# A change to a kernel

A Trainium2 kernel in Tile. Each change is traced through the code before it is run; then its result is given, and at the end why.

## The inputs

From the reference program:

~~~python
D_MODEL = 1024
BATCH = 1
SEQ = 128
DEPTH = 2
DEC_BATCH = 1
DEC_SEQ = 1024
PAST_LEN = 256
F32 = jnp.float32
GRID_W = 64
N_HEADS = 8
N_KV = 2
HEAD_DIM = 64
Q_GROUP = N_HEADS // N_KV
ATT_WIDTH = N_HEADS * HEAD_DIM
KV_WIDTH = N_KV * HEAD_DIM
ROPE_AXIS_DIM = HEAD_DIM // 2
ROPE_THETA = 10000.0
Q_BLOCK = 128
SC_WIDTH = D_MODEL - ATT_WIDTH
CONV_WIDTH = 3
C_HEADS = 8
C_DK = D_MODEL // C_HEADS
C_DV = D_MODEL // C_HEADS
C_WIDTH = C_HEADS * C_DK
CHUNK = 32
D_FF = 2816
N_ATTN_LAYERS = (DEPTH + 1) // 2
N_REC_LAYERS = DEPTH // 2
EVEN_IN_WIDTH = ATT_WIDTH + 2 * KV_WIDTH + 3 * SC_WIDTH
EVEN_SPLITS = (ATT_WIDTH, ATT_WIDTH + KV_WIDTH, ATT_WIDTH + 2 * KV_WIDTH,
               ATT_WIDTH + 2 * KV_WIDTH + SC_WIDTH, ATT_WIDTH + 2 * KV_WIDTH + 2 * SC_WIDTH)
ALPHA = (2 * DEPTH) ** 0.25
BETA = (8 * DEPTH) ** -0.25
EPS = 1e-6
kernel_name = 'hybrid_diffusion_prefix_trunk_step'
_drawn_inputs = setup_inputs
def setup_inputs(seed: int = 0) -> dict:
    key = jax.random.key(seed)
    ks = jax.random.split(key, 25)
    def nrm(idx, shape, scale):
        return jax.random.normal(ks[idx], shape, F32) * scale
    d_in = D_MODEL ** -0.5
    return {
        'x_prompt': nrm(0, (BATCH, SEQ, D_MODEL), 1.0),
        'x_sample': nrm(1, (DEC_BATCH, DEC_SEQ, D_MODEL), 1.0),
        'cache_k': nrm(2, (DEC_BATCH, N_ATTN_LAYERS, PAST_LEN, N_KV, HEAD_DIM), 1.0),
        'cache_v': nrm(3, (DEC_BATCH, N_ATTN_LAYERS, PAST_LEN, N_KV, HEAD_DIM), 1.0),
        'state_hgrn': nrm(4, (DEC_BATCH, N_REC_LAYERS, 2, C_HEADS, C_DK, C_DV), 0.5),
        'c': nrm(5, (DEC_BATCH, D_MODEL), 1.0),
        'c_ctx': nrm(6, (D_MODEL,), 1.0),
        'w_mod': nrm(7, (DEPTH, D_MODEL, 6 * D_MODEL), 0.5 * d_in),
        'b_mod': nrm(8, (DEPTH, 6 * D_MODEL), 0.02),
        'ln1_g': 1.0 + nrm(9, (DEPTH, D_MODEL), 0.02),
        'ln1_b': nrm(10, (DEPTH, D_MODEL), 0.02),
        'ln2_g': 1.0 + nrm(11, (DEPTH, D_MODEL), 0.02),
        'ln2_b': nrm(12, (DEPTH, D_MODEL), 0.02),
        'attn_w_in': nrm(13, (N_ATTN_LAYERS, D_MODEL, EVEN_IN_WIDTH), d_in),
        'attn_q_gain': 1.0 + nrm(14, (N_ATTN_LAYERS, HEAD_DIM), 0.02),
        'attn_k_gain': 1.0 + nrm(15, (N_ATTN_LAYERS, HEAD_DIM), 0.02),
        'sconv_w': nrm(16, (N_ATTN_LAYERS, CONV_WIDTH, SC_WIDTH), CONV_WIDTH ** -0.5),
        'attn_w_out': nrm(17, (N_ATTN_LAYERS, ATT_WIDTH + SC_WIDTH, D_MODEL), (ATT_WIDTH + SC_WIDTH) ** -0.5 * BETA),
        'hgrn_w_in': nrm(18, (N_REC_LAYERS, D_MODEL, 5 * C_WIDTH), d_in),
        'hgrn_lb_logits': nrm(19, (DEPTH, 2, C_WIDTH), 0.5),
        'hgrn_norm_g': 1.0 + nrm(20, (N_REC_LAYERS, C_DV), 0.02),
        'hgrn_w_out': nrm(21, (N_REC_LAYERS, C_WIDTH, D_MODEL), C_WIDTH ** -0.5 * BETA),
        'ffn_w_up': nrm(22, (DEPTH, D_MODEL, 2 * D_FF), d_in),
        'ffn_conv_w': nrm(23, (DEPTH, CONV_WIDTH, 2 * D_FF), CONV_WIDTH ** -0.5),
        'ffn_w_down': nrm(24, (DEPTH, D_FF, D_MODEL), D_FF ** -0.5 * BETA),
    }
def setup_inputs(seed=0):
    import zlib
    import numpy as np
    out = dict(_drawn_inputs(seed))
    spreads = {}
    factors = {'cache_k': 8.0,
     'cache_v': 8.0,
     'state_hgrn': 8.0,
     'attn_q_gain': 8.0,
     'attn_k_gain': 9.023,
     'hgrn_norm_g': 48.764}
    for name, (base, spread) in spreads.items():
        noise = np.random.default_rng([zlib.crc32(name.encode()), seed]).standard_normal(out[name].shape)
        drawn = base * np.exp(spread * noise) if base else spread * noise
        out[name] = jnp.asarray(drawn.astype(out[name].dtype))
    for name, factor in factors.items():
        out[name] = (out[name] * factor).astype(out[name].dtype)
    return out
~~~

## The kernel

This version passes the check below. Parts that the changes do not touch are left out, as marked.

~~~python
from contextlib import ExitStack
import numpy as np
import concourse.bass as bass
import concourse.tile as tile
from concourse import mybir
from concourse.masks import make_identity
F32 = mybir.dt.float32
F32R = mybir.dt.float32r
U8 = mybir.dt.uint8
I32 = mybir.dt.int32
AF = mybir.ActivationFunctionType
ALU = mybir.AluOpType
ET = mybir.EngineType
AX = mybir.AxisListType
PSUM = bass.MemoryType.PSUM
P = 128
D = 1024
KT = 8
NT = 9
NTOK = 1152
# ... lines 21 to 27 left out
PW = 1160
IW = 388
OW = 386
# ... lines 31 to 39 left out
    [(1, 384, 386, 384)],
    [(1, 768, 770, 384)],
]
FGROUPS = [[0, 1], [2, 3, 4, 5], [6, 7, 8, 9], [10, 11, 12, 13], [14, 15, 16, 17], [18, 19, 20, 21]]
def r32(ap):
    return ap.bitcast(F32)
def oidx(t):
    return 0 if t == 0 else 129 + 128 * (t - 1)
def hsegs(c, padded):
# ... lines 49 to 54 stand in the diff
    def __init__(self, halves):
        self.halves = halves
    def ks(self, k, kk, c0, n):
        return self.halves[k // 4][:, k % 4:k % 4 + kk, c0:c0 + n]
    def k(self, k, c0, n):
        return self.halves[k // 4][:, k % 4, c0:c0 + n]
def build(tc, ins, outs, consts):
    nc = tc.nc
    ctx = ExitStack()
    mm = nc.tensor.matmul
    cst = ctx.enter_context(tc.tile_pool(name="cst", reuse_waits="tile", bufs=1))
    wp = ctx.enter_context(tc.tile_pool(name="wp", reuse_waits="tile", bufs=1))
    hp = ctx.enter_context(tc.tile_pool(name="hp", reuse_waits="tile", bufs=1))
    def mm3(ps, l, r, start, stop):
        mm(ps, l[0], r[0], start=start, stop=False)
        mm(ps, l[0], r[1], start=False, stop=False)
        mm(ps, l[1], r[0], start=False, stop=stop)
    def wload(src, a, b):
# ... lines 73 to 77 left out
        nc.scalar.activation(hi[:, :n], raw[:, :n], AF.Copy)
# ... lines 79 to 81 left out
    def wcols(w, c0, n=P):
        return w[:, c0:c0 + n].rearrange("(k p) f -> p k f", p=P)
    def zero_pads(t, cols=((0, 1), (129, 130), (1154, PW))):
        for a, b in cols:
            nc.vector.tensor_copy(t[:, :, a:b], zt[:, 0:1].unsqueeze(1).to_broadcast([P, 4, b - a]))
    ident = cst.tile([P, P], F32, name="ident")
    make_identity(nc, ident)
    zt = cst.tile([P, 1], F32, name="zt")
# ... lines 90 to 95 stand in the diff
    fcw = cst.tile([P, 264], F32, name="fcw")
    sil = cst.tile([P, 2, KT], F32, name="sil")
    mods = cst.tile([P, 2, 2, 48], F32, name="mods")
    s1 = cst.tile([P, 2, KT], F32, name="s1")
    hgb = cst.tile([P, 2, 2, 2, 2, KT], F32, name="hgb")
    lbc = cst.tile([P, 2, 16], F32, name="lbc")
    def mod_col(l, cond, j, k):
        return mods[:, l, cond, j * KT + k:j * KT + k + 1]
    def mod_chunk(l, f0, psp, tag):
        wm = ins["w_mod"][l].rearrange("(k p) f -> p k f", p=P)
        acc = accp.tile([P, 2, 512], F32, tag="macc", name="macc")
        for kk in range(0, KT, 2):
            raw = accp.tile([P, 1024], F32, tag="mraw", bufs=mbufs, name="mraw")
            nc.sync.dma_start(raw.rearrange("p (a b) -> p a b", b=512), wm[:, kk:kk + 2, f0:f0 + 512])
            for k in (kk, kk + 1):
                r = raw[:, (k - kk) * 512:(k - kk + 1) * 512]
                for cond in range(2):
                    if k == 0:
                        nc.vector.tensor_scalar(acc[:, cond, :], r, sil[:, cond, k:k + 1], None, op0=ALU.mult)
                    else:
                        nc.vector.scalar_tensor_tensor(acc[:, cond, :], r, sil[:, cond, k:k + 1],
# ... lines 117 to 129 stand in the diff
        while pending:
            pending.pop(0)()
    def new_h(padded=True):
        hT = tuple(Halves([hp.tile([P, 4, PW], F32R, tag=f"h{q}{a}", name=f"h{q}{a}") for a in range(2)])
                   for q in range(2))
        if padded:
            for t in hT:
                for half in t.halves:
                    zero_pads(half)
        return hT
    def ln_scales(l, i):
# ... lines 141 to 143 left out
        for cond in range(2):
            o = hgb[:, l, i, cond]
            nc.vector.tensor_scalar(o[:, 1, :], mods[:, m, cond, (j + 1) * KT:(j + 2) * KT], 1.0, None, op0=ALU.add)
            nc.vector.tensor_tensor(o[:, 0, :], o[:, 1, :], g, op=ALU.mult)
            nc.vector.tensor_tensor(o[:, 1, :], o[:, 1, :], b, op=ALU.mult)
            nc.vector.tensor_tensor(o[:, 1, :], o[:, 1, :], mods[:, m, cond, j * KT:(j + 1) * KT], op=ALU.add)
    def ln_group(c, y, l, i, tbank, bank, xn_tile, small, tmp=None, hT=None, segs=None, resid=None, final=None):
        xns = ln_stats(c, y, tbank, xn_tile, small, resid, final)
        if final is None:
            ln_out(c, y, l, i, xns, bank, tmp, hT, segs)
    def ln_stats(c, y, tbank, xn_tile, small, resid=None, final=None):
        xns = []
        for t in range(3 * c, 3 * c + 3):
            xn = xn_tile(t)
            st = small.tile([P, 2, 6], F32, tag="bst", bufs=3, name="bst")
            mv = small.tile([P, 4], F32, tag="bmv", bufs=3, name="bmv")
            rr = resid(t) if resid is not None else None
            srcs = [None, None]
            for hf in range(2):
                ps = tbank()
                for k in range(4):
                    nc.tensor.transpose(ps[:, k * P:(k + 1) * P], y[:, 4 * hf + k, t * P:(t + 1) * P], ident)
                half = xn[:, hf * 512:(hf + 1) * 512]
                if rr is not None:
                    nc.vector.scalar_tensor_tensor(half, rr[:, hf * 512:(hf + 1) * 512], ALPHA, ps,
                                                   op0=ALU.mult, op1=ALU.add)
                    srcs[hf] = half
                else:
                    srcs[hf] = ps
                nc.vector.bn_stats(st[:, hf, :], srcs[hf])
# ... lines 174 to 178 left out
            if rr is not None:
                srcs = [xn]
            w = D // len(srcs)
            for a, src in enumerate(srcs):
                nc.scalar.activation(xn[:, a * w:(a + 1) * w], src, AF.Identity, bias=mv[:, 3:4], scale=mv[:, 2:3])
            if final is None:
                xns.append(xn)
            else:
                g, b, dst = final
                nc.vector.tensor_tensor(xn, xn, g, op=ALU.mult)
# ... lines 189 to 195 stand in the diff
            t2 = tmp()[:, :768].rearrange("p (a b) -> p a b", b=384)
            for k in (k0, k0 + 1):
                ps = bank()
                for q in range(3):
                    nc.tensor.transpose(ps[:, q * P:(q + 1) * P], xns[q][:, k * P:(k + 1) * P], ident)
# ... lines 201 to 212 stand in the diff
            off = 0
            for cond, h0, n in segs:
                hi = hT[0].ks(k0, 2, h0, n)
                lo = hT[1].ks(k0, 2, h0, n)
                nc.scalar.activation(hi, t2[:, :, off:off + n], AF.Copy)
                nc.gpsimd.tensor_tensor(lo, t2[:, :, off:off + n], r32(hi), op=ALU.subtract)
                off += n
# ... lines 220 to 222 left out
    hT = new_h()
    def bank(name):
        return pd.tile([P, 512], F32, tag="d", name=name)
    with ExitStack() as st:
        pd = st.enter_context(tc.tile_pool(name="pdS", reuse_waits="tile", bufs=5, space=PSUM))
        sp = st.enter_context(tc.tile_pool(name="sp", reuse_waits="tile", bufs=1))
# ... lines 229 to 238 left out
        ps = bank("psA")
        nc.tensor.transpose(ps[:, 0:P], rA, ident)
        nc.vector.tensor_copy(colA, ps[:, 0:P])
        nc.scalar.activation(sil.rearrange("p c k -> p (c k)"), ps[:, 96:112], AF.Silu)
        sel = sp.tile([4, 2], F32, name="sel")
        nc.vector.tensor_tensor(sel, ident[0:4, 0:2], ident[0:4, 2:4], op=ALU.add)
# ... lines 245 to 248 left out
        def load_x(q):
            cols = slice(q * 256, (q + 1) * 256)
            xq.append(sp.tile([P, NT, 256], F32, tag="xq", bufs=3, name="xq"))
            nc.sync.dma_start(xq[q][:, 1:, :], ins["x_sample"][0].rearrange("(t p) d -> p t d", p=P)[:, :, cols])
            nc.sync.dma_start(xq[q][:, 0, :], ins["x_prompt"][0][:, cols])
        psk = pu.tile([P, 3, 512], F32, tag="u", name="psu")
        wm = ins["w_mod"][0].rearrange("(k p) (j f) -> p k j f", p=P, j=6)
        def modulation(b):
            parts = []
            for a in range(2):
# ... lines 259 to 264 left out
                nc.scalar.activation(hi, r3, AF.Copy)
                nc.vector.tensor_tensor(lo, r3, r32(hi), op=ALU.subtract)
                parts.append((hi, lo))
            psr = bank("psr")
            for a in range(2):
                for k in range(4):
                    for n, part in enumerate(parts[a]):
                        mm(psr[0:4, 0:256], cs[:, 4 * a + k, :], part[:, k, :], start=a + k + n == 0,
                           stop=a * k * n == 3)
            row = sp.tile([4, 256], F32, tag="row", bufs=2, name="row")
            nc.scalar.activation(row, psr[0:4, 0:256], AF.Copy)
            psm = psr[:, 256:260]
            for j in range(2):
                mm(psm[:, 2 * j:2 * j + 2], row[:, j * P:(j + 1) * P], sel, start=True, stop=True)
            for j in range(2):
                m = mods[:, 0, :, j * KT + b]
                nc.vector.tensor_tensor(m, psm[:, 2 * j:2 * j + 2], colA[:, j * KT + b:j * KT + b + 1]
                                        .to_broadcast([P, 2]), op=ALU.add)
            nc.vector.tensor_scalar(s1[:, :, b], mods[:, 0, :, KT + b], 1.0, None, op0=ALU.add)
        def modulate(b):
            ht = sp.tile([P, NTOK], F32, tag="ht", bufs=2, name="ht")
            for c in (2, 1, 0):
                ps = bank("psx")
                for q in range(3):
                    nc.tensor.transpose(ps[:, q * P:(q + 1) * P], xq[b // 2][:, 3 * c + q, b % 2 * P:(b % 2 + 1) * P],
                                        ident)
# ... lines 291 to 316 left out
        ps = bank("psB")
# ... lines 318 to 320 left out
        ps = bank("psC")
# ... lines 322 to 348 left out
        ps = pu.tile([P, 3, 512], F32, tag="u", name="psu")
# ... lines 350 to 355 left out
    with ExitStack() as st:
        wk = st.enter_context(tc.tile_pool(name="wk", reuse_waits="tile", bufs=1))
# ... lines 358 to 395 left out
        for j in (4, 5, 0, 1, 2, 3):
# ... lines 397 to 403 left out
            for c in (2, 1, 0):
# ... lines 405 to 411 left out
                t0, n, off = (1, 2, P) if c == 0 else (3 * c, 3, 0)
# ... lines 413 to 426 left out
                nc.vector.tensor_reduce(ss[:, :6], sq.rearrange("p (g d) -> p g d", d=HD),
                                        axis=AX.X, op=ALU.add)
                nc.vector.tensor_scalar(ss[:, :6], ss[:, :6], 1.0 / HD, EPS, op0=ALU.mult, op1=ALU.add)
                nc.gpsimd.tensor_tensor(ss[:, :6], ss[:, :6], mhalf[:, :6], op=ALU.pow)
                nc.vector.tensor_tensor(qn.rearrange("p (g d) -> p g d", d=HD),
                                        qn.rearrange("p (g d) -> p g d", d=HD),
                                        ss[:, :6].unsqueeze(2).to_broadcast([P, 6, HD]), op=ALU.mult)
                g = gains[:, 1 if j == 4 else 0].rearrange("p a b -> p (a b)")
                nc.vector.tensor_tensor(qn.rearrange("p (t d) -> p t d", d=P),
                                        qn.rearrange("p (t d) -> p t d", d=P),
                                        g.unsqueeze(1).to_broadcast([P, 3, P]), op=ALU.mult)
                t1 = work([P, 384], "t1")
                t2 = work([P, 384], "t2")
                nc.vector.tensor_tensor(t1[:, :m], qn[:, off:off + m],
                                        ctab[:, t0 - 1:t0 - 1 + n, :].rearrange("p t d -> p (t d)"), op=ALU.mult)
                x4 = qn[:, off:off + m].rearrange("p (g s d) -> p g s d", s=2, d=16)
                s4 = stab[:, t0 - 1:t0 - 1 + n, :].rearrange("p t d -> p (t d)").rearrange(
                    "p (g s d) -> p g s d", s=2, d=16)
                o4 = t2[:, :m].rearrange("p (g s d) -> p g s d", s=2, d=16)
                for s in range(2):
                    nc.gpsimd.tensor_tensor(o4[:, :, s, :], x4[:, :, 1 - s, :], s4[:, :, s, :], op=ALU.mult)
                if j == 4:
                    nc.vector.tensor_tensor(kn[:, t0:t0 + n, :], t1[:, :m].rearrange("p (t d) -> p t d", d=P),
                                            t2[:, :m].rearrange("p (t d) -> p t d", d=P), op=ALU.add)
                    if c == 0:
                        nc.sync.dma_start(outs[2][0, 0].rearrange("t h d -> t (h d)"), qn[:, 0:P])
                        nc.scalar.activation(kn[:, 0, :], qn[:, 0:P], AF.Copy)
# ... lines 454 to 456 left out
                else:
                    dst = qtok[:, :, j * P:(j + 1) * P]
                    if c == 0:
                        nc.scalar.activation(dst[:, 0, :], qn[:, 0:P], AF.Copy)
                    nc.vector.tensor_tensor(dst[:, t0:t0 + n, :], t1[:, :m].rearrange("p (t d) -> p t d", d=P),
                                            t2[:, :m].rearrange("p (t d) -> p t d", d=P), op=ALU.add)
    sp_ = ap.enter_context(tc.tile_pool(name="scp", reuse_waits="tile", bufs=1))
    sc32 = sp_.tile([P, 4, SW], F32, name="sc32")
    with ExitStack() as st:
        wk = st.enter_context(tc.tile_pool(name="wkc", reuse_waits="tile", bufs=1))
# ... lines 467 to 469 left out
        for j in range(4):
# ... lines 471 to 473 left out
            nc.scalar.activation(cg, ps[:, :, :IW], AF.Copy)
# ... lines 475 to 479 left out
            yv = wk.tile([P, 3, OW], F32, tag="cg", bufs=2, name="yv")
            nc.scalar.activation(yv, pr[:, :, 1:1 + OW], AF.Copy, scale=cw[1])
            nc.vector.scalar_tensor_tensor(yv, pr[:, :, 0:OW], cw[0], yv, op0=ALU.mult, op1=ALU.add)
            nc.vector.scalar_tensor_tensor(yv, pr[:, :, 2:2 + OW], cw[2], yv, op0=ALU.mult, op1=ALU.add)
# ... lines 484 to 487 left out
            nc.vector.tensor_tensor(sc32[:, j, :].rearrange("p (a b) -> p a b", b=OW), ps[:, :, :OW], yv,
# ... lines 489 to 492 left out
    with ExitStack() as st:
        at = st.enter_context(tc.tile_pool(name="at", reuse_waits="tile", bufs=1))
        pB = st.enter_context(tc.tile_pool(name="pB", reuse_waits="tile", bufs=8, space=PSUM))
        def bank(name):
            return pB.tile([P, 512], F32, tag="b", name=name)
        for t in rhsa:
            zero_pads(t, ((128, 129), (1153, SW)))
        I2 = at.tile([P, HD], F32, name="I2")
        nc.vector.tensor_tensor(I2, ident[:, 0:HD], ident[:, HD:P], op=ALU.add)
        pslot = [pmem[q][:, a * 1280:(a + 1) * 1280] for a in range(3) for q in range(2)]
        pslot += [at.tile([P, 1280], F32, name=f"pslot{a}") for a in range(2)]
        turn = {"p": 0, "kt": 0}
        groups = [(t, kv) for t in (8, 7, 6, 5, 4, 3, 0, 2, 1) for kv in range(2)]
        pieces = [(g, n) for g, (t, kv) in enumerate(groups) for n in range(10 if t else 1)]
        steps = pieces
        LEAD = 15
        qsts, rss, atts, Pss, pos, PTs, pts = {}, {}, {}, {}, {}, {}, {}
        exps, later = [], {}
        def at_step(i, f):
            later.setdefault(i, []).append(f)
        def prep_q(t, i):
            qs = wp.tile([P, 1024], F32, tag="wraw", bufs=2, name="qs").rearrange(
                "p (h a d) -> p h a d", a=2, d=HD)
            qr = at.tile([P, 512], F32R, tag="qr", bufs=1, name="qr")
            nc.gpsimd.tensor_scalar(qr, qtok[:, t, :], -0.125, 0.0, op0=ALU.mult, op1=ALU.add)
            q3 = qtok[:, t, :].rearrange("p (h d) -> p h d", d=HD)
# ... lines 519 to 524 left out
            def half(a):
                pt = bank("ppq")
                for h in range(4):
                    nc.tensor.transpose(pt[:, h * P:(h + 1) * P], qf[:, (4 * a + h) * P:(4 * a + h + 1) * P], ident)
                nc.scalar.activation(qsts[t][:, 4 * a:4 * a + 4, :], pt.rearrange("p (a b) -> p a b", b=P), AF.Copy)
# ... lines 530 to 533 left out
        def part(ps, h, kv, k0, n):
            for v in range(2):
                mm(ps, h, kst[:, 2 * kv + v, k0:k0 + n], start=v == 0, stop=v == 1)
        def piece(g, n):
            t, kv = groups[g]
            qst, rs, h0 = qsts[t], rss[t], 4 * kv
            S = bank("S")
            if n == 0:
                if t == 0:
                    pp = at.tile([P, 512], F32, tag="pp", bufs=2, name="pp")
                    Pss[g] = [pp[:, hh * P:(hh + 1) * P] for hh in range(4)]
# ... lines 545 to 547 left out
            if t == 0:
                for hh in range(4):
                    part(S[:, hh * P:(hh + 1) * P], qst[:, h0 + hh, :], kv, 1280, P)
                mx = at.tile([P, 4], F32, tag="mx0", bufs=2, name="mx0")
                def after():
                    nc.vector.tensor_reduce(mx, S.rearrange("p (a b) -> p a b", b=P), axis=AX.X, op=ALU.min)
                    def ex():
                        for hh in range(4):
                            nc.scalar.activation(Pss[g][hh], S[:, hh * P:(hh + 1) * P], AF.Exp, bias=mx[:, hh:hh + 1],
                                                 scale=-1.0, accum_out=rs[:, h0 + hh, 0:1])
# ... lines 558 to 565 left out
            ha = 2 * pair
            if m == 2:
                for b in range(2):
                    part(S[:, 256 * b:256 * b + 256], qst[:, h0 + ha + b, :], kv, 1024, 256)
            else:
                part(S, qst[:, h0 + ha + m // 3, :], kv, 512 * (m % 3 % 2) if m < 2 else 512 * (m - 3), 512)
            def after():
                if m == 2:
                    nc.vector.tensor_reduce(mx[:, 4:6], S.rearrange("p (a b) -> p a b", b=256), axis=AX.X, op=ALU.min)
                else:
                    q = m if m < 2 else m - 1
                    nc.vector.tensor_reduce(mx[:, q:q + 1], S, axis=AX.X, op=ALU.min)
# ... lines 578 to 580 left out
                hh = ha + b
                nc.vector.scalar_tensor_tensor(mx[:, 6 + b:7 + b], mx[:, 2 * b:2 * b + 1], mx[:, 2 * b + 1:2 * b + 2],
                                               mx[:, 4 + b:5 + b], op0=ALU.min, op1=ALU.min)
                Pt = Pss[g][hh]
                def ex(S_, c0, n_, d0, col):
                    nc.scalar.activation(Pt[:, d0:d0 + n_], S_[:, c0:c0 + n_], AF.Exp, bias=mx[:, 6 + b:7 + b],
                                         scale=-1.0, accum_out=rs[:, h0 + hh, col:col + 1])
# ... lines 588 to 590 left out
        def flip(i):
            g, kt = steps[i]
            pt = bank("ppp")
            for hh in range(4):
                nc.tensor.transpose(pt[:, hh * P:(hh + 1) * P], Pss[g][hh][:, kt * P:(kt + 1) * P], ident)
            pts[i] = pt
        def high(i):
# ... lines 598 to 601 left out
            if i % 5 == 5 - 1:
                p32 = wp.tile([P, 1024], F32, tag="wraw", bufs=2, name="p32")[:, :512]
                nc.scalar.activation(p32, pts.pop(i), AF.Copy)
                nc.gpsimd.tensor_scalar(PT[:, 0, :], p32, 1.0, 0.0, op0=ALU.mult, op1=ALU.add)
                nc.gpsimd.tensor_tensor(PT[:, 1, :], p32, r32(PT[:, 0, :]), op=ALU.subtract)
            else:
                nc.scalar.activation(PT[:, 0, :], pts[i], AF.Copy)
# ... lines 609 to 612 left out
        def values(i, now):
# ... lines 614 to 616 left out
            if kt == 0:
                pos[g] = bank("po")
            PT, po = PTs.pop(i), pos[g]
            vk = vst[:, kt if t else 10, kv].rearrange("p a d -> p (a d)")
            mm(po, vk, PT[:, 0, :], start=kt == 0, stop=False)
            mm(po, vk, PT[:, 1, :], start=False, stop=kt == nk - 1)
            if kt == nk - 1:
                finish(g, now)
        def finish(g, i):
# ... lines 626 to 630 left out
            def f0():
                nc.scalar.activation(osb, pos.pop(g), AF.Copy)
                if t:
                    nc.vector.tensor_reduce(rv, rs, axis=AX.X, op=ALU.add)
                    nc.vector.reciprocal(rv, rv)
                else:
                    nc.vector.reciprocal(rv.unsqueeze(2), rs[:, :, 0:1])
            def f1():
                pt = box["f"] = bank("ppf")
                for hh in range(4):
                    mm(pt[:, hh * HD:(hh + 1) * HD], osb[:, hh * P:(hh + 1) * P], I2, start=True, stop=True)
            def f2():
                nc.vector.tensor_tensor(atts[t][:, kv * 256:(kv + 1) * 256].rearrange("p (h d) -> p h d", d=HD),
                                        box["f"][:, 0:256].rearrange("p (h d) -> p h d", d=HD),
                                        rv.unsqueeze(2).to_broadcast([P, 4, HD]), op=ALU.mult)
            def f3():
                pt = box["a"] = bank("ppa")
                for a in range(4):
                    nc.tensor.transpose(pt[:, a * P:(a + 1) * P], atts[t][:, a * P:(a + 1) * P], ident)
            def f4():
                o = oidx(t)
                p3 = box["a"].rearrange("p (a b) -> p a b", b=P)
                nc.scalar.activation(rhsa[0][:, :, o:o + P], p3, AF.Copy)
# ... lines 654 to 662 stand in the diff
                for q in ([0] if i == -LEAD - 3 else [p + 4] if i > -LEAD - 3 else []):
                    if 0 <= q < total and pieces[q][1] == 0 and groups[pieces[q][0]][1] == 0:
                        prep_q(groups[pieces[q][0]][0], i - 1 if q else i - 2)
                if 0 <= i < total:
                    flip(i)
                if exps:
                    exps.pop(0)()
                if 0 <= i - 1 < total:
                    low(i - 1)
                if 0 <= i - PVL < total:
                    values(i - PVL, i)
                if 0 <= i < total:
# ... lines 675 to 679 left out
                after = piece(*pieces[p]) if 0 <= p < total else None
        rhsb = [hp.tile([P, 4, PW], F32R, tag=f"h{q}1", name=f"rb{q}") for q in range(2)]
        for a, b in ((768, SW), (384, 768), (0, 384)):
            for j in range(4):
                hi = rhsb[0][:, j, a:b]
                nc.scalar.activation(hi, sc32[:, j, a:b], AF.Copy)
# ... lines 686 to 691 left out
    with ExitStack() as st:
        wk = st.enter_context(tc.tile_pool(name="wk3", reuse_waits="tile", bufs=1))
# ... lines 694 to 697 left out
        hT = rhsA
        def resid(t):
            xx = wk.tile([P, D], F32, tag="xx", bufs=3, name="xr")
# ... lines 701 to 704 left out
        for c in (2, 1, 0):
# ... lines 706 to 709 left out
            for d in range(KT):
# ... lines 711 to 715 left out
                for cond, a, y0, m in DEV[c]:
                    nc.scalar.activation(y[:, d, y0:y0 + m], ps[:, a - o0:a - o0 + m], AF.Copy,
                                         scale=mod_col(0, cond, 2, d))
            if c == 0:
                for t in hT:
                    for half in t.halves:
                        zero_pads(half)
            def bank():
# ... lines 724 to 726 left out
            ln_group(c, y, 0, 0, lambda: pt_.tile([P, 512], F32, tag="t", name="psl"), bank, lambda t: wk.tile([P, D], F32, tag="xn", bufs=6, name="xn"), wk,
                     lambda: wk.tile([P, 768], F32, tag="ht", bufs=3, name="ht"), hT, hsegs(c, True), resid)
    def ffn(l, hT, mod_list, tail):
        with ExitStack() as st:
            fp = st.enter_context(tc.tile_pool(name=f"fp{l}", reuse_waits="tile", bufs=1))
# ... lines 732 to 774 left out
            for gi, grp in enumerate(FGROUPS):
# ... lines 776 to 804 left out
                else:
                    su.close()
                    pl = st.enter_context(tc.tile_pool(name=f"plF{l}", reuse_waits="tile", bufs=6 if l else 4, space=PSUM))
                    def bank():
# ... lines 809 to 818 left out
    def tail0(c, fp, bank, cvt):
# ... lines 820 to 823 left out
        def tmp():
# ... lines 825 to 829 left out
    state = {}
    ffn(0, hT, mod_todo + [(1, f0) for f0 in range(0, 6144, 512)], tail0)
    hT = state["h"]
    with ExitStack() as st:
        gp = st.enter_context(tc.tile_pool(name="gp", reuse_waits="tile", bufs=1))
# ... lines 835 to 841 left out
        m32 = gp.tile([P, 4 * SW], I32, tag="X", name="m32")[:, :7 * P].rearrange("p (a b) -> p a b", b=P)
# ... lines 843 to 865 left out
        def wtile(name):
            return gp.tile([P, 384], F32, tag="w", bufs=8, name=name)
# ... lines 868 to 876 left out
        class Head:
# ... lines 878 to 910 left out
            def begin(self):
                self.X = gp.tile([P, 4, NTOK], F32, tag="X", name="X")
# ... lines 913 to 917 left out
            def arrays(self, c):
                X, fb, q, cols = self.X, self.fb, self.q.pop(c), colsof(c)
# ... lines 920 to 930 left out
            def level(self, lv, c):
                X, cols = self.X, colsof(c)
                hh = 1 << lv
# ... lines 934 to 939 left out
                for q3 in range(3):
                    c0 = c * 384 + q3 * P
# ... lines 942 to 944 left out
                for half, arrs in ((0, slice(0, 2)), (1, slice(2, 4))):
                    x = X[:, arrs, cols].rearrange("p a (n s r) -> p a n s r", s=2, r=hh)[:, :, :, half, :]
                    eng = nc.vector if half else nc.gpsimd
                    eng.tensor_tensor(x, x, t4[:, :, :, 1 - half].unsqueeze(3).to_broadcast([P, 2, nb, hh]),
# ... lines 949 to 955 left out
                nc.vector.copy_predicated(self.sT[:, 3 * c:3 * c + 3, :],
                                          masks[:, lv:lv + 1, :].to_broadcast([P, 3, P]), t3(ps[:, :384]))
            def state_at(self, dr, t):
                if t == (8 if dr else 1):
                    return self.S0[:, dr, :]
                return self.X[:, KBB if dr else KBF, t * P:(t + 1) * P]
            def flip(self, dr, c):
                pt = pmt()
                for q3 in range(3):
                    t = 3 * c + q3
                    nc.tensor.transpose(pt[:, q3 * P:(q3 + 1) * P],
                                        self.X[:, KBB if dr else KBF, t * P:(t + 1) * P], ident)
                kb = wtile("kb")
                nc.scalar.activation(kb, pt[:, :384], AF.Copy)
                return kb
            def states(self, dr, c, kb):
                pt = pst()
                for q3 in range(3):
                    mm(pt[:, q3 * P:(q3 + 1) * P], kb[:, q3 * P:(q3 + 1) * P], self.V[:, 3 * c + q3, :],
                       start=True, stop=True)
                for q3 in (range(2, -1, -1) if dr else range(3)):
                    t = 3 * c + q3
                    d = pt[:, q3 * P:(q3 + 1) * P]
                    if t == 0:
                        ns = gp.tile([P, P], F32, tag="ns", bufs=2, name="ns")
                        nc.scalar.activation(ns, d, AF.Copy)
# ... lines 982 to 985 left out
            def output(self, c):
                po = pst()
                X = self.X
                for q3 in range(3):
                    t = 3 * c + q3
                    cols = slice(t * P, (t + 1) * P)
                    o = po[:, q3 * P:(q3 + 1) * P]
                    mm(o, self.sT[:, t, :], self.V[:, t, :], start=True, stop=t == 0)
                    if t:
                        mm(o, X[:, QAB, cols], self.state_at(1, t), start=False, stop=False)
                        mm(o, X[:, QAF, cols], self.state_at(0, t), start=False, stop=True)
                sq = wtile("sq")
                ss = gp.tile([P, 4], F32, tag="ss", bufs=2, name="ss")
                nc.scalar.activation(sq, po[:, :384], AF.Square)
                nc.vector.tensor_reduce(ss[:, :3], t3(sq), axis=AX.X, op=ALU.add)
                nc.vector.tensor_scalar(ss[:, :3], ss[:, :3], 1.0 / P, EPS, op0=ALU.mult, op1=ALU.add)
                nc.gpsimd.tensor_tensor(ss[:, :3], ss[:, :3], mhalf[:, 0:3], op=ALU.pow)
                self.on = wtile("on")
                nc.vector.tensor_tensor(t3(self.on), t3(po[:, :384]),
                                        ss[:, :3].unsqueeze(2).to_broadcast([P, 3, P]), op=ALU.mult)
                return self.on
            def gated(self, c, on):
                oT = pmt()
                for q3 in range(3):
                    nc.tensor.transpose(oT[:, q3 * P:(q3 + 1) * P], on[:, q3 * P:(q3 + 1) * P], ident)
                og = wtile("og")
# ... lines 1012 to 1014 left out
                nc.scalar.activation(hi, og, AF.Copy)
                nc.vector.tensor_tensor(lo, og, r32(hi), op=ALU.subtract)
                self.oh[c] = (hi, lo)
            def project(self, c):
                wo, oh = self.wo, self.oh.pop(c)
                def step(d):
# ... lines 1021 to 1026 stand in the diff
                                                       op0=ALU.mult, op1=ALU.add)
                return [(seq.index(self.h), lambda d=d: step(d)) for d in range(KT)]
        soon = []
        heads = [Head(h) for h in range(8)]
        def pi(h):
            return (1024 + h * P, heads[h].ev_i)
        def pg(h):
# ... lines 1034 to 1047 left out
        def ahead(n):
            while at["loaded"] < min(n, len(seq)):
                e = seq[at["loaded"]]
                if isinstance(e, int):
                    heads[e].wo = wload(w_out[e * P:(e + 1) * P, :].unsqueeze(1), 1, D)
# ... lines 1053 to 1068 left out
        def fill(n):
            for _ in range(n):
                at["turn"] += 1
                if ops and at["turn"] % 3 == 0:
                    ops.pop(0)[1]()
                elif at["n"] <= at["last"]:
                    next(todo, None)
                elif ops:
                    ops.pop(0)[1]()
# ... lines 1078 to 1085 left out
        xs = gp.tile([P, 4, NTOK], F32, tag="X", name="X")
        hts = [gp.tile([P, NTOK], F32, tag=tag, name=tag)[:, :768] for tag in ("sT", "sg")]
        def bank(n):
            ring["b"] += 1
            if ring["b"] % 2 == n:
# ... lines 1091 to 1093 left out
        def tmp():
            ring["h"] += 1
            return hts[ring["h"] % 2]
        ring = {"b": 0, "h": 0}
        x0 = None
        for n, (c, a) in enumerate((c, a) for c in (2, 1, 0) for a in range(3)):
            if n == FIRST[0]:
# ... lines 1101 to 1107 stand in the diff
        heads[0].begin()
        for c in (2, 1, 0):
            chunk(w, heads[0].ev_f(1), c)
        with tc.manual_schedule(engines={ET.PE}):
            for h in range(8):
                hd = heads[h]
                if h:
                    hd.begin()
                at["last"] = seq.index(pq(h + 1) if h < 7 else pg(7))
                for c in (2, 1, 0):
                    fill(FILL["arrays"])
                    hd.arrays(c)
                if h:
                    ops += heads[h - 1].project(0)
                for lv in range(7):
                    for c in (2, 1, 0):
                        hd.level(lv, c)
                        fill(FILL["level"])
                if h:
                    upto(pi(h))
                settle()
                k02 = hd.flip(0, 0), hd.flip(1, 2)
                fill(FILL["state"])
                k11 = hd.flip(0, 1), hd.flip(1, 1)
                fill(FILL["state"])
                hd.states(0, 0, k02[0])
                hd.states(1, 2, k02[1])
                fill(FILL["state"])
                k20 = hd.flip(0, 2), hd.flip(1, 0)
                fill(FILL["state"])
                hd.states(0, 1, k11[0])
                hd.states(1, 1, k11[1])
                fill(FILL["state"])
# ... lines 1141 to 1149 left out
                fill(FILL["out"])
                o1 = hd.output(1)
                fill(FILL["out"])
                hd.gated(2, o2)
                ahead(seq.index(h) + 1)
                fill(FILL["out"])
# ... lines 1156 to 1158 left out
                fill(FILL["out"])
                ops += hd.project(1)
                fill(FILL["out"])
# ... lines 1162 to 1169 left out
        wk = st.enter_context(tc.tile_pool(name="wk4", reuse_waits="tile", bufs=1))
        state["h"] = new_h()
        ln_scales(1, 0)
        turn = {"t": 0, "b": 0, "x": 0, "ht": 0}
        xs, hts = [], []
        def ring(key, tiles):
            turn[key] += 1
            return tiles[turn[key] % len(tiles)]()
        def stats(c):
            def xn(t):
                turn["x"] += 1
                if 3 < turn["x"] < 8:
                    return xs[0][:, turn["x"] - 4, :D]
                return wk.tile([P, D], F32, tag="xn", bufs=3, name="xn")
# ... lines 1184 to 1190 stand in the diff
            return pm.tile([P, 512], F32, tag="m", name="psl")
        def psc_bank():
            return psc.tile([P, 512], F32, tag="s", name="psl")
        def pout_bank():
            return pout.tile([P, 512], F32, tag="o", name="psl")
        def run(steps):
# ... lines 1197 to 1207 left out
        xs.append(gp.tile([P, 4, NTOK], F32, tag="X", name="X"))
        for tag in ("V", "sT"):
            t = gp.tile([P, NT, P], F32, tag=tag, name=tag).rearrange("p a b -> p (a b)")[:, :768]
            hts.append(lambda t=t: t)
        hts.append(lambda: wk.tile([P, 768], F32, tag="ht", bufs=1, name="ht"))
# ... lines 1213 to 1219 left out
    def tail1(c, fp, bank, cvt):
        if c == 2:
            for n, name in enumerate(("ln2_g", "ln2_b")):
                state[n] = fp.tile([P, D], F32, name=f"fin{n}")
                nc.sync.dma_start(state[n], ins[name][1].partition_broadcast(P))
        def dst(t):
            return outs[0][0] if t == 0 else outs[1][0, (t - 1) * P:t * P, :]
        ln_group(c, y, 1, 1, bank, bank, lambda t: cvt("xn")[:, :D], fp, final=(state[0], state[1], dst))
    ffn(1, state["h"], [], tail1)
    ctx.close()
def _tables():
# ... lines 1231 to 1234 left out
    ang = np.concatenate([row[:, None] * inv, col[:, None] * inv], axis=-1).astype(np.float32)
    c, s = np.cos(ang), np.sin(ang)
    ct = np.concatenate([c[:, :16], c[:, :16], c[:, 16:], c[:, 16:]], axis=-1)
    stb = np.concatenate([-s[:, :16], s[:, :16], -s[:, 16:], s[:, 16:]], axis=-1)
    def lay(a):
        a = np.concatenate([a, a], axis=-1).reshape(8, 128, 128).transpose(1, 0, 2)
# ... lines 1241 to 1243 left out
    m = np.stack([(x >> lv) == 1 for lv in range(7)], axis=1).astype(np.int32)
# ... lines 1245 to 1250 left out
def kernel(**inputs):
# ... lines 1252 to 1254 left out
    arrays, ins, outs, consts = {}, {}, [], {}
    for name in _INS:
        a = np.ascontiguousarray(inputs[name])
        arrays[f"in_{name}_dram"] = a
        ins[name] = nc.dram_tensor(f"in_{name}_dram", a.shape, mybir.dt.from_np(a.dtype), kind="ExternalInput").ap()
    for name, a in _tables().items():
        arrays[f"const_{name}_dram"] = a
        consts[name] = nc.dram_tensor(f"const_{name}_dram", a.shape, mybir.dt.from_np(a.dtype),
                                      kind="ExternalInput").ap()
    for i, (shape, dtype) in enumerate(_OUTS):
        dt = mybir.dt.from_np(np.dtype(dtype))
        outs.append(nc.dram_tensor(f"out_{i}_dram", shape, dt, kind="ExternalOutput").ap())
# ... lines 1267 to 1270 left out
~~~

## The check

Each version is built for the chip and then run in the instruction-level simulator with its race detector on. The run must end, and the outputs must be finite and agree with the reference within bounds. A version can fail by a data race, a semaphore race, a deadlock, NaN or inf, wrong values, a read of memory that it has not written, or a refusal by the build. The simulator fills memory that was never written with NaN and refuses most reads of bytes that still belong to an earlier tile. Tile gives a tile its slot at its first write; tiles of one tag take their slots in the order in which the code first writes them, while other ready work may be reordered; a deadlock over slots is found when the kernel is built.

## Change 1, to the kernel above

~~~diff
--- before.py
+++ after.py
@@ -49,6 +49,9 @@
     return [(cond, h0 if padded else y0, n) for cond, y0, h0, n in GSEG[c]]
 FILL = {"arrays": 2, "level": 3, "state": 4, "out": 6}
 FIRST = [1, 3]
+YV = ()
+HA = ()
+PA = (1, 4, 7)
 WHOLE = [slice(0, 3)]
 EACH = [slice(2, 3), slice(1, 2), slice(0, 1)]
 class Halves:
@@ -90,6 +93,8 @@
     nc.vector.memset(zt, 0.0)
     mhalf = cst.tile([P, 8], F32, name="mhalf")
     nc.vector.memset(mhalf, -0.5)
+    one = cst.tile([P, 1], F32, name="one")
+    nc.vector.memset(one, 1.0)
     colA = cst.tile([P, P], F32, name="colA")
     colB = cst.tile([P, P], F32, name="colB")
     colL = cst.tile([P, 64], F32, name="colL")
@@ -117,13 +122,14 @@
                                                        acc[:, cond, :], op0=ALU.mult, op1=ALU.add)
         def finish():
             c0 = f0 // P
+            ps = psp.tile([P, 512], F32, tag=tag, name="mps")
             for cond in range(2):
-                ps = psp.tile([P, 512], F32, tag=tag, name="mps")
                 for f in range(4):
-                    nc.tensor.transpose(ps[:, f * P:(f + 1) * P], acc[:, cond, f * P:(f + 1) * P], ident)
-                m = mods[:, l, cond, c0:c0 + 4]
-                nc.vector.tensor_reduce(m, ps.rearrange("p (f k) -> p f k", k=P), axis=AX.X, op=ALU.add)
-                nc.vector.tensor_tensor(m, m, colA[:, l * 48 + c0:l * 48 + c0 + 4], op=ALU.add)
+                    mm(ps[:, 4 * cond + f:4 * cond + f + 1], acc[:, cond, f * P:(f + 1) * P], one, start=True,
+                       stop=True)
+            nc.vector.tensor_tensor(mods[:, l, :, c0:c0 + 4], ps[:, 0:8].rearrange("p (c f) -> p c f", f=4),
+                                    colA[:, l * 48 + c0:l * 48 + c0 + 4].unsqueeze(1).to_broadcast([P, 2, 4]),
+                                    op=ALU.add)
         pending.append(finish)
     pending = []
     def mod_finish():
@@ -189,7 +195,7 @@
                 nc.gpsimd.tensor_tensor(xn, xn, b, op=ALU.add)
                 nc.sync.dma_start(dst(t), xn)
         return xns
-    def ln_out(c, y, l, i, xns, bank, tmp, hT, segs, share=False):
+    def ln_out(c, y, l, i, xns, bank, tmp, hT, segs, yv=(), ha=()):
         gc = (0 if i == 0 else 32) + l * KT
         bc = gc + 16
         for k0 in range(0, KT, 2):
@@ -201,12 +207,17 @@
                 off = 0
                 for cond, h0, n in segs:
                     o = hgb[:, l, i, cond]
-                    nc.vector.tensor_scalar(t2[:, k - k0, off:off + n], ps[:, off:off + n], o[:, 0, k:k + 1],
-                                            o[:, 1, k:k + 1], op0=ALU.mult, op1=ALU.add)
+                    hh = t2[:, k - k0, off:off + n]
+                    if k in ha:
+                        nc.scalar.activation(hh, ps[:, off:off + n], AF.Identity, bias=o[:, 1, k:k + 1],
+                                             scale=o[:, 0, k:k + 1])
+                    else:
+                        nc.vector.tensor_scalar(hh, ps[:, off:off + n], o[:, 0, k:k + 1], o[:, 1, k:k + 1],
+                                                op0=ALU.mult, op1=ALU.add)
                     off += n
                 yy = y[:, k, c * 384:(c + 1) * 384]
                 yb, yg = colL[:, bc + k:bc + k + 1], colL[:, gc + k:gc + k + 1]
-                if share and k % 2:
+                if k in yv:
                     nc.vector.tensor_scalar(yy, ps[:, 0:384], yg, yb, op0=ALU.mult, op1=ALU.add)
                 else:
                     nc.scalar.activation(yy, ps[:, 0:384], AF.Identity, bias=yb, scale=yg)
@@ -654,9 +665,9 @@
                 nc.vector.tensor_tensor(rhsa[1][:, :, o:o + P], p3, r32(rhsa[0][:, :, o:o + P]), op=ALU.subtract)
             for n, f in enumerate((f0, f1, f2) + ((f3, f4) if kv else ())):
                 at_step(i + n, f)
-        with tc.manual_schedule(engines={ET.PE, ET.Activation, ET.DVE}):
+        with tc.manual_schedule(engines={ET.PE, ET.Activation}):
             after = None
-            PVL = 3
+            PVL = 5
             total = len(steps)
             for i in range(-LEAD - 3, total + 8):
                 p = i + LEAD
@@ -1021,6 +1032,13 @@
                     ps = pout.tile([P, 512], F32, tag="o", name="pso")
                     mm3(ps[:, :384], (wo[0][:, 0, d * P:(d + 1) * P], wo[1][:, 0, d * P:(d + 1) * P]), oh, True, True)
                     segs = [(0, 0, 128), (1, 128, 256)] if c == 0 else [(1, 0, 384)]
+                    if self.h == 7 and d in PA:
+                        pc = wtile("pc")
+                        for cond, a, m in segs:
+                            nc.scalar.activation(pc[:, a:a + m], ps[:, a:a + m], AF.Copy, scale=mod_col(1, cond, 2, d))
+                        yy = y[:, d, c * 384:(c + 1) * 384]
+                        nc.gpsimd.tensor_tensor(yy, yy, pc, op=ALU.add)
+                        return
                     for cond, a, m in segs:
                         yy = y[:, d, c * 384 + a:c * 384 + a + m]
                         nc.vector.scalar_tensor_tensor(yy, ps[:, a:a + m], mod_col(1, cond, 2, d), yy,
@@ -1101,7 +1119,7 @@
                 x0 = ln_stats(0, y, lambda: bank(0), lambda t: xs[:, t, :D], gp)
             if n == FIRST[1]:
                 ln_out(0, y, 0, 1, x0, lambda: pout.tile([P, 512], F32, tag="o", name="psl"), tmp, hT,
-                       hsegs(0, False), True)
+                       hsegs(0, False), (1, 3, 5, 7))
             chunk(*w0[a], c)
         settle()
         w = load(pf(0, 1)[0])
@@ -1184,7 +1202,7 @@
             return ln_stats(c, y, lambda: ring("t", [pp_bank, pm_bank]), xn, wk)
         def out(c, xns):
             ln_out(c, y, 1, 0, xns, lambda: ring("b", [psc_bank, pout_bank] if c else [pout_bank]),
-                   lambda: ring("ht", hts), state["h"], hsegs(c, True), True)
+                   lambda: ring("ht", hts), state["h"], hsegs(c, True), YV, HA)
         def pp_bank():
             return pp.tile([P, 512], F32, tag="p", name="psl")
         def pm_bank():
~~~

### Trace

1. The diff, hunk by hunk.
 - Constants `YV = ()`, `HA = ()`, `PA = (1, 4, 7)`.
 - A new `cst` tile `one`, [P, 1] F32, set to 1.0.
 - `mod_chunk.finish`: one PSUM tile for both conds, 8 one-column matmuls, one DVE add into `mods[:, l, :, c0:c0 + 4]`.
 - `ln_out` signature: `share` becomes `yv`, `ha`.
 - `ln_out` body: `hh` on ScalarE if `k in ha`; `yy` on VectorE if `k in yv`.
 - Attention: `ET.DVE` leaves the manual schedule; `PVL` goes from 3 to 5. This touches `PTs`, tag `b` banks, `later`, and `rhsa`.
 - `project.step`: for head 7 and d in 1, 4, 7, ScalarE scales `ps` into a `wtile("pc")` and GpSimd adds into `y`.
 - The two `ln_out` calls pass `(1, 3, 5, 7)` and `YV, HA`.

2. `one`. It is written by `nc.vector.memset(one, 1.0)` in the set-up, before any `finish` closure can run. Its growth is a single padded column. Closed.

3. `finish` values. Before: transpose f put `acc[p, f*128+r]` at `ps[r, f*128+p]`, and the reduce summed over p. Now: `mm(ps[:, 4 * cond + f:4 * cond + f + 1], acc[:, cond, f * P:(f + 1) * P], one, ...)` gives `lhsT.T @ rhs`, so row r holds the sum over p of `acc[p, cond, f*128+r]`. This is the same number. For cond 0, f 0 the column is 0; for cond 1, f 3 it is 7.

4. `finish` accumulation bits. Each matmul has `start=True` in one bank. The Trainium skill's PSUM page says that `first_mm` clears the bits of the whole bank, not the data. Could a later start spoil an earlier column? Every group is a single matmul, so no later matmul adds to a column already done. The data survive, and the add reads exactly columns 0:8. The shapes are [P, 2, 4] for output, `ps` view and broadcast `colA`. VectorE has one PSUM input. Both matmul operands are F32 in SBUF. Closed.

5. `ln_out` in the gp stage. `(1, 3, 5, 7)` equals the old `share and k % 2` for k in 0..7, and `ha` defaults to `()`, so the code there is equivalent. `ln_group` passes neither argument; its old default was False, and `k in ()` is False. Closed as unchanged.

6. `ln_out` in `out`. `YV` is empty, so the odd `yy` moves from VectorE to ScalarE as `Identity` with `bias=yb, scale=yg`, the form the even ones already used. The result is `ps*yg + yb` either way. VectorE and ScalarE both read one bank here, and dependency tracking serialises them. Closed. `HA` is empty, so the new ScalarE branch for `hh` never runs.

7. `project.step`. For c = 0 the segs are (0, 0, 128) and (1, 128, 256): `pc[:, 0:128]` and `pc[:, 128:384]` are written. For c = 1 and 2 it is `pc[:, 0:384]`. All 384 columns are written before the GpSimd read. GpSimd reads `yy` and `pc`, both SBUF, so its lack of PSUM access is respected. `y + ps*mod` matches the old formula. Is `return` inside the loop over c or d? It ends `step(d)`, which handles one d. The tag `w` has 8 slots, and `pc` dies right after the add, which waits only on ScalarE and on earlier `y` writers. Head 7 projections for c = 1, 2 come near the tail; other `w` holders there are in part left out. Nothing printed makes `pc` wait on a later reader of its own.

8. Attention, DVE out of the manual set. The vector reductions keep their data dependencies; only their order among ready work becomes free. PE and ScalarE keep the code's order. No printed line reads a VectorE result without a tracked tile. Closed.

9. `PVL = 5` and `PT`. At step i, `values(i - PVL, i)` precedes `high(i)` if that stands in the omitted lines 675 to 679. Live `PT` tiles then number five (i-4..i) against three before. The number of buffers stands in lines 598 to 601, which are left out, so a slot deadlock cannot be shown or excluded.

10. `PVL = 5` and `rs`. Steps: groups run 8, 7, 6, 5, 4, 3, 0, 2, 1 with two kv each; t = 4 ends at step 99, so its kv 1 `f0` runs at 104. The pieces of t = 2 start at p = 122, at i = 107, and their exps follow. With three buffers, t = 2 would reuse t = 4's slot: 104 is before 107. The shift keeps this order. Closed for that count; the count itself is left out.

11. `PVL = 5` and the loop's end. `pieces` holds 16 groups of 10 and 2 of 1, so `total` = 162. The loop is `range(-LEAD - 3, total + 8)`, so i runs -18..169. A first trip, i = -18, has no values. A middle trip, i = 14: `values(9, 14)` ends group 0 with kv 0 and places f0..f2 at steps 14, 15, 16.

12. Last trips. The last step is 161, group (t = 1, kv = 1), kt = 9. `values(161, i)` runs when i - 5 = 161, so at i = 166. Its `finish(g, now)` gets 166, and `for n, f in enumerate((f0, f1, f2) + ((f3, f4) if kv else ())): at_step(i + n, f)` stores f0 at 166, f1 at 167, f2 at 168, f3 at 169 and f4 at 170. With PVL 3 the call came at 164 and f4 sat at 168, within the range. Now 170 lies beyond the last trip, 169.

13. Can anything else run entry 170? `later` is filled only by `at_step`. Its use must lie in lines 675 to 679, inside the loop, since line 680 is the last of the body and line 681 is `rhsb = ...`. No flush stands between. Lines 686 to 691 are left out and follow the `rhsb` copy; nothing printed suggests a drain there. So f4 for t = 1 is lost.

14. What f4 would have written. `o = oidx(1)` = 129, so `rhsa[0][:, :, 129:257]` and `rhsa[1][:, :, 129:257]`. The printed `zero_pads` loop over `rhsa` in the attention block writes only columns 128:129 and 1153:SW. Other f4 calls write 0:128 and 257 upwards (`oidx(2)` = 257). So these 128 columns are not written in either half before the projection's chunk c = 0.

15. Who reads them? `rhsa` is the attention half of the output projection's moving operand. The chunk c = 0 must take sample tile 1 from columns 129..256; `DEV` covers all tokens. Its matmuls read bytes that no instruction of this tile wrote. `rhsb` takes the tags `h{q}1`, the slots of the earlier `hT`; that `rhsa` likewise sits on `h{q}0` is likely, though its line is left out. The bytes then still belong to an earlier tile; in fresh memory they would be NaN.

16. Weighing. The lost f4 follows from the numbers on every schedule, and its first effect is a read of unwritten columns of `rhsa` in the projection. A slot deadlock from five live `PT` tiles would come earlier, at the build, but rests on unseen counts. The `finish`, `ln_out` and `pc` edits hold. The forecast is a refused read of never-written or foreign bytes.

Verdict before the run: it reads memory that it has not written, or goes out of bounds (chance of passing: 8 in 100).

### Result

The version read memory that it had not written, or went out of bounds.

~~~text
RuntimeError: Attempt to read data for sbuf tensor ra0_2879 (id: 308) accessed memory that's potentially conflicting with
  - h00_87 (line 139, 
~~~

## Trying a fix

Steps 12 to 15 found this fault: `ra0_2879` is `rhsa[0]`, read where `f4` never wrote, on bytes still owned by `h00_87`. The message is cut after "line 139". A repair can let trip 170 run; deriving the loop's end from `PVL` keeps the new delay.

~~~diff
--- before.py
+++ after.py
@@ -670,5 +670,5 @@
             PVL = 5
             total = len(steps)
-            for i in range(-LEAD - 3, total + 8):
+            for i in range(-LEAD - 3, total + PVL + 5):
                 p = i + LEAD
                 for q in ([0] if i == -LEAD - 3 else [p + 4] if i > -LEAD - 3 else []):
~~~

The last trip becomes 171, so `f3` at 169 and `f4` at 170 both run and columns 129 to 256 of both halves of `rhsa` are written. The guards on `total` keep the added trips from starting new pieces. The build got past slot allocation with `PVL = 5`, so the count of `PT` buffers is no longer a doubt. A second fault in the later `pc` or `finish` edits could still show, but the trace finds none. Chance of passing: 90 in 100.

The patched version passed the check.

The run confirms that one more needed trip, 170, completes `rhsa`; the patched version was not run on a chip. The patch cures the fault: the filed write now takes place. The line that runs a filed action is left out, so the patch rests on its standing inside the loop; the pass with only the loop's end changed bears that out. It gives up no part of the change, since `PVL` stays 5, and trip 171 has no deferred action of `finish` to run. The `finish`, `pc` and `YV` edits passed only together with the rest, so none is proven alone.

## Why change 1 failed

The deciding rule comes from the code: the loop's last trip must not come before the last step filed through `at_step`, which is `total - 1 + PVL + 4`. Before the change, the constant 8 covered this by one spare trip: 168 against 169. A delay longer by two used up that spare and one trip more.

A chip would be harmed too (not run): sample tile 1's attention output would be missing and stale bytes used in its place.

The trace in hindsight. The forecast of the trace was right. Step 12 decided it, by carrying the last trip through to the end of the loop.

Step 15 called the shared slot "likely", as its line is left out; the message confirms it for `rhsa[0]`. Step 13 inferred from left-out lines that nothing drains `later` after the loop; the failing run bears that out. The slot doubt of step 9 is settled: the failing version was built and reached a read, and the patched version passed with the same `PVL`. The three buffers of step 10 stayed a guess. The first result did not test the new `finish` or the `pc` path by value; the patched version passed with both in place.

To carry over. When a software-pipelined loop's delay grows, recompute the trip that must run the last item's last deferred action, and compare it with the loop's final trip.
